# Forward pass through seven stages of mixers, expert lookup and feed-forward blocks

A Trainium2 kernel in Tile, and a series of changes to it. Each change is traced through the code, then its result is given.

The kernel keeps a 256 by 1024 activation `h` in SBUF and passes it through seven stages: `mix1`, `peer`, `ple`, `even`, `ffn0`, `odd` and `ffn1`. Most weights arrive by `nc.sync.dma_start`, are split into a high and a low `F32R` part, and are multiplied on the tensor engine by the three products of `mm3` into PSUM tiles of the pools `acc` and `smp`. `load_early` fetches the first weight chunks of the next stage into the list `early`, and `wload` takes the pair at its front whenever the list holds one. Work that can fill gaps is written as generators: `spread` registers one with a rate, `tick`, which `lin_m` and `proj_out` call after each weight chunk, advances it, and `finish` runs it to its end. Tile orders accesses to each tile from the order in which the code writes them, so the place where a generator is advanced decides which value a read sees.

## The inputs

The reference program's inputs, by name, type and shape:

~~~text
x: float32 [1, 256, 1024]
p: float32 [1, 1, 256, 256]
mix_norm: float32 [1, 1024]
w_in: float32 [1, 1024, 3352]
hg_lb_logits: float32 [2, 512]
hg_out_norm: float32 [1, 512]
nsa_q_norm: float32 [1, 64]
nsa_k_norm: float32 [1, 3, 64]
cmp_pe: float32 [1, 2, 32, 64]
cmp_w1: float32 [1, 2, 2048, 64]
cmp_w2: float32 [1, 2, 64, 64]
nsa_out_norm: float32 [1, 512]
w_out: float32 [1, 1024, 1024]
ffn_norm: float32 [1, 1024]
peer_wq: float32 [1, 1024, 2048]
peer_keys: float32 [1, 8, 2, 128, 128]
peer_u: float32 [1, 16384, 1024]
peer_v: float32 [1, 16384, 1024]
ple_proj: float32 [1, 256, 1024]
ple_gate_norm: float32 [1, 1024]
ple_gate_w: float32 [1, 1024, 1024]
mix_norm_g_2: float32 [2, 1024]
even_w_in_2: float32 [1, 1024, 3584]
sb_q_gain_2: float32 [1, 64]
sb_k_gain_2: float32 [1, 64]
ret_out_gain_2: float32 [1, 128]
even_w_out_2: float32 [1, 1024, 1024]
odd_w_in_2: float32 [1, 1024, 3088]
gla_w_alpha_2: float32 [1, 16, 512]
gla_b_alpha_2: float32 [1, 512]
gla_out_gain_2: float32 [1, 256]
odd_w_out_2: float32 [1, 1024, 1024]
ffn_norm_g_2: float32 [2, 1024]
ffn_w_up_2: float32 [2, 1024, 5632]
ffn_conv_w_2: float32 [2, 3, 2816]
ffn_conv_b_2: float32 [2, 2816]
ffn_w_down_2: float32 [2, 2816, 1024]
~~~

## The kernel

This version passes the check below. Parts that the changes do not touch are left out, as marked.

~~~python
import itertools
import math
from contextlib import ExitStack
import numpy as np
import concourse.bass as bass
import concourse.tile as tile
from concourse import mybir
F32 = mybir.dt.float32
F32R = mybir.dt.float32r
BF16 = mybir.dt.bfloat16
F16 = mybir.dt.float16
U32 = mybir.dt.uint32
AF = mybir.ActivationFunctionType
ALU = mybir.AluOpType
AX = mybir.AxisListType
P = 128
T = 256
D = 1024
KT = 8
EPS = 1e-6
NEG = -1e30
NKEY = 128
DFF = 2816
NF = DFF // P
VEC = {}
def _vec(name, n):
    VEC[name] = (sum(w for _, w in VEC.values()), n)
# ... lines 28 to 31 left out
NVEC = sum(w for _, w in VEC.values())
NSA_ORDER = [0, 4, 1, 5, 2, 6, 3, 7]
CST = ["ident", "iota", "seg_ref", "seg_cum", "seg_rest", "after", "before", "ones"]
WSCALE = 2.0 ** 14
AHEAD = 3
class Kern:
    def __init__(self, ctx, nc, tc, A):
        self.nc, self.tc, self.A = nc, tc, A
        pool = lambda name, bufs=1, **kw: ctx.enter_context(tc.tile_pool(name=name, bufs=bufs, **kw))
# ... lines 41 to 45 left out
        self.acc = pool("acc", 4, space=bass.MemoryType.PSUM)
        self.smp = pool("smp", 4, space=bass.MemoryType.PSUM)
        self.early, self.feed, self.deferred, self.spreading = [], [], [], []
    def consts(self):
        nc, A = self.nc, self.A
        self.c = {}
        self.h = self.res.tile([P, 2, D], F32, name="h")
        self.vec = self.cst.tile([P, NVEC], F32, name="vecs")
        self.mats(self.cst, 0, 2, nc.scalar)
        for g in range(2):
            for th in range(2):
                cs = slice(g * 512, (g + 1) * 512)
                (nc.scalar if g else nc.sync).dma_start(self.h[:, th, cs], A["x"][:, th, cs])
            if g == 0:
                nc.scalar.dma_start(self.vec, A["vecs"])
        self.load_early()
        self.mhalf = self.cst.tile([P, 1], F32, name="mhalf")
        nc.vector.memset(self.mhalf, -0.5)
        self.last_act = None
        self.log_exp_tables()
    def log_exp_tables(self):
        with ExitStack() as es:
            if self.last_act is not None:
                es.enter_context(self.tc.issue_after(self.last_act.ins))
            self.nc.scalar.preload_act_table_set("natural_log_exp_and_others")
    def mats(self, pool, lo, hi, eng=None):
        c = pool.tile([P, hi - lo, P], F32, name=f"cmat{lo}")
        (eng or self.nc.gpsimd).dma_start(c, self.A["cmat"][:, lo:hi, :])
        for i in range(lo, hi):
            self.c[CST[i]] = c[:, i - lo, :]
        return c
    def v(self, name, i=0, n=1):
        o = VEC[name][0]
        return self.vec[:, o + i:o + i + n]
    def accum(self):
        return self.acc.tile([P, 512], F32, name="acc", tag="acc")
    def ps(self):
        return self.smp.tile([P, 512], F32, name="sm", tag="sm")
    def wload(self, src, cols=1024, lo_eng=None):
        self.ahead(AHEAD)
        if self.early:
            return self.early.pop(0)
        return self.wload_now(src, cols, lo_eng)
    def ahead(self, n):
        while len(self.early) < n and self.feed:
            self.early.append(self.wload_now(*self.feed.pop(0)))
    def wload_now(self, src, cols=1024, lo_eng=None):
        nc = self.nc
        raw = self.wst.tile([P, 1024], F32, name="raw", tag="raw", bufs=4)[:, :cols]
        self.last_dma = nc.sync.dma_start(raw, src)
        hi = self.wst.tile([P, 1024], F32R, name="whi", tag="whi", bufs=3)
        lo = self.wst.tile([P, 1024], F32R, name="wlo", tag="wlo", bufs=3)
        nc.scalar.activation(hi[:, :cols], raw, AF.Copy)
        (lo_eng or nc.vector).tensor_tensor(lo[:, :cols], raw, hi[:, :cols].bitcast(F32), op=ALU.subtract)
        return hi, lo
    def load_early(self):
        A = self.A
        first = {"mix1": lambda: [A["w_in_m"][0, i] for i in range(2)], "peer": lambda: [A["peer_wq"][i] for i in range(2)],
                 "ple": lambda: [A["ple_proj"][i] for i in range(2)], "even": lambda: [A["even_in"][0, i] for i in range(2)],
                 "ffn0": lambda: [A["ffn_up"][0, 0, i] for i in range(2)], "ffn1": lambda: [A["ffn_up"][1, 0, i] for i in range(2)],
                 "odd": lambda: [A["odd_ga"], A["odd_in"][0, 0]]}
        if self.stage is not None:
            self.early = [self.wload_now(w, w.shape[-1], eng) for w, eng in zip(first[self.stage](), (self.nc.gpsimd, None))]
    def mm3(self, ps, a, b, start, stop):
        mm = self.nc.tensor.matmul
        mm(ps, a[0], b[0], start=start, stop=False)
        mm(ps, a[1], b[0], start=False, stop=False)
        mm(ps, a[0], b[1], start=False, stop=stop)
    def mm_chunk(self, accs, xs, w, ks, ncol, first, last, kb0=0):
        xh, xl = xs
        wh, wl = w
        for th in range(2):
            ts = slice(th * P, (th + 1) * P)
            for kk, k in enumerate(ks):
                cs = slice((kb0 + kk) * ncol, (kb0 + kk + 1) * ncol)
                self.mm3(accs[th], (xh[:, k, ts], xl[:, k, ts]), (wh[:, cs], wl[:, cs]),
                         first and kk == 0, last and kk == len(ks) - 1)
    def lin_m(self, xs, chunks, kbs, ncol, ahead_of_last=None):
        accs = [self.accum()[:, :ncol] for _ in range(2)]
        k = 0
        for c, (src, kb) in enumerate(zip(chunks, kbs)):
            w = self.wload(src, kb * ncol)
            if c == len(chunks) - 1 and ahead_of_last is not None:
                ahead_of_last()
            self.mm_chunk(accs, xs, w, range(k, k + kb), ncol, c == 0, c == len(chunks) - 1)
            k += kb
            self.tick()
        return accs
    def defer(self, chunks, fn):
        self.deferred.append([chunks, fn])
    def spread(self, gen, rate=1.0):
        self.spreading.append([gen, rate, 0.0])
    def tick(self):
# ... lines 139 to 151 left out
    def flush(self):
        while self.deferred:
            self.tick()
    def finish(self, gen):
        for _ in gen:
            pass
        self.unspread(gen)
    def unspread(self, gen):
        self.spreading = [g for g in self.spreading if g[0] is not gen]
    def lin_512(self, xs, w, g, ahead_of_last=None):
        return self.lin_m(xs, [w[g, c] for c in range(4)], [2] * 4, 512, ahead_of_last)
    def lin_s(self, xs, src, ps):
        self.lin_s_k(xs, self.wload(src), ps, range(KT))
# ... lines 165 to 173 left out
    def lin_s_pair(self, xs, srcs, pss):
        ws = [self.wload(src) for src in srcs]
        for ks in (range(4), range(4, 8)):
            for w, ps in zip(ws, pss):
                self.lin_s_k(xs, w, ps, ks)
    def new_xs(self):
        return [self.xs.tile([P, KT, T], F32R, name=n, tag=n) for n in ("xh", "xl")]
# ... lines 181 to 190 left out
    def diag(self, r, th):
        dg = self.small.tile([P, P], F32, name="diag", tag="diag", bufs=1)
        self.nc.vector.tensor_scalar(dg, self.c["ident"], r[:, th:th + 1], None, op0=ALU.mult)
        return dg
    def entry(self, g):
        nc = self.nc
        if self.next is None:
            return
        if g == 0:
            self.nx = self.new_xs()
            self.ss = self.small.tile([P, 2, 2], F32, name="ss", tag="ss")
        for k in range(4 * g, 4 * g + 4):
            ps = self.ps()
            for th in range(2):
                nc.tensor.transpose(ps[:, th * P:(th + 1) * P], self.h[:, th, k * P:(k + 1) * P], self.c["ident"])
            last = self.split(self.nx, k, slice(0, T), ps[:, :T], self.next)
        with self.tc.issue_after(last[0].ins):
            for th in range(2):
                junk = self.small.tile([P, 512], BF16, name="junk", tag="junk", bufs=1)
                nc.scalar.activation(junk, self.h[:, th, g * 512:(g + 1) * 512], AF.Square, accum_out=self.ss[:, th, g:g + 1])
        if g == 1:
            ss = self.ss
            s2 = self.small.tile([P, 2], F32, name="s2", tag="s2")
            r = self.small.tile([P, 2], F32, name="rstd", tag="rstd")
            n = self.small.tile([P, 2], F32, name="nrstd", tag="nrstd")
            nc.vector.tensor_tensor(s2, ss[:, :, 0], ss[:, :, 1], op=ALU.add)
            nc.vector.tensor_scalar(s2, s2, 1.0 / D, EPS, op0=ALU.mult, op1=ALU.add)
            nc.gpsimd.tensor_tensor(r, s2, self.mhalf.to_broadcast([P, 2]), op=ALU.pow)
            nc.vector.tensor_scalar(n, r, -1.0, None, op0=ALU.mult)
            self.rs = [r[:, th:th + 1] for th in range(2)]
            self.nrs = [n[:, th:th + 1] for th in range(2)]
            self.r2 = r
    def leave(self, th, g):
        if self.next is None:
            cs = slice(g * 512, (g + 1) * 512)
            self.nc.sync.dma_start(self.out[:, th, cs], self.h[:, th, cs])
    def rstd_rows(self, pool):
        nc = self.nc
        ones = pool.tile([P, P], F32, name="ones_sq")
# ... lines 230 to 233 left out
        bc = pool.tile([P, T], F32, name="rstd_rows")
        nc.scalar.activation(bc, ps[:, :T], AF.Copy)
        return bc
    def add_h(self, acc, th, g, scale=None):
        hs = self.h[:, th, g * 512:(g + 1) * 512]
        if scale is None:
            self.nc.vector.tensor_tensor(hs, acc, hs, op=ALU.add)
        else:
            self.nc.vector.scalar_tensor_tensor(hs, acc, scale, hs, op0=ALU.mult, op1=ALU.add)
    def proj_operand(self, pool):
        return [pool.tile([P, KT, T], F32R, name=n) for n in ("mxh", "mxl")]
    def proj_half(self, xs, mixed, half, gain):
        for k in range(4 * half, 4 * half + 4):
            ps = self.ps()
            for th in range(2):
                self.nc.tensor.transpose(ps[:, th * P:(th + 1) * P], mixed[:, th, k * P:(k + 1) * P], self.c["ident"])
            self.split(xs, k, slice(0, T), ps[:, :T], gain)
    def proj_out(self, xs, mixed, w, gain, rest):
        accs = [[self.accum() for _ in range(2)] for _ in range(2)]
        for n in range(2):
            if n == 1:
                self.finish(rest)
                self.proj_half(xs, mixed, 1, gain)
            for g in range(2):
                for c in range(2):
                    cc = 2 * n + c
                    wc = self.wload(w[g, cc])
                    if n == 1 and g == 1 and c == 1:
                        self.load_early()
                        self.entry(0)
                    self.mm_chunk(accs[g], xs, wc, (2 * cc, 2 * cc + 1), 512, n == 0 and c == 0, n == 1 and c == 1)
                    self.tick()
                if n == 1:
                    for th in range(2):
                        self.add_h(accs[g][th], th, g)
                        self.leave(th, g)
        self.entry(1)
    def head_rstd(self, src, n, d, p=P, tag="sq", scale=None):
        nc = self.nc
        sq = self.wk.tile([P, 512], F32, name="sq", tag=tag, bufs=2 if tag == "sq" else 1)
        nc.scalar.activation(sq[:p, :n * d], src, AF.Square, scale=1.0 if scale is None else scale)
        ss = self.small.tile([P, 16], F32, name="hss", tag="hss" + tag)
        nc.vector.tensor_reduce(ss[:p, :n], sq[:p, :n * d].rearrange("p (n d) -> p n d", n=n), axis=AX.X, op=ALU.add)
        r = self.small.tile([P, 16], F32, name="hrs", tag="hrs" + tag)
# ... lines 278 to 280 left out
    def sigmoid(self, out, src, neg):
        nc = self.nc
        nc.scalar.activation(out, src, AF.Exp, scale=neg)
        nc.scalar.activation(out, out, AF.Ln, bias=1.0)
        nc.scalar.activation(out, out, AF.Exp, scale=-1.0)
    def heads_T(self, acc, dst, th, gain):
        nc = self.nc
        r = self.head_rstd(acc, 8, 64, scale=self.rs[th])
        qn = self.wk.tile([P, 512], F32, name="qn", tag="w512")
        nc.vector.scalar_tensor_tensor(qn.rearrange("p (h d) -> p h d", h=8), acc.rearrange("p (h d) -> p h d", h=8), self.rs[th],
                                       r[:, :, None].to_broadcast([P, 8, 64]), op0=ALU.mult, op1=ALU.mult)
        def rest():
            ps = self.ps()
            for j in range(4):
                nc.tensor.transpose(ps[:, j * P:(j + 1) * P], qn[:, j * P:(j + 1) * P], self.c["ident"])
            nc.scalar.activation(dst[:, :, th * P:(th + 1) * P], ps.rearrange("p (j t) -> p j t", j=4), AF.Identity, scale=gain)
        self.defer(2 + th, rest)
    def mix1(self):
        nc, tc, A = self.nc, self.tc, self.A
        xs = self.nx
        with ExitStack() as es:
            mp = es.enter_context(tc.tile_pool(name="mix1", bufs=1))
            wk = self.wk = es.enter_context(tc.tile_pool(name="mix1w", bufs=3))
            cps = ExitStack()
            cp = cps.enter_context(tc.tile_pool(name="cmp", bufs=1))
            def const(pool, name, shape):
                t = pool.tile(shape, F32, name=name)
                nc.sync.dma_start(t, A[name])
                return t
            mixed = mp.tile([P, 2, D], F32, name="mixed")
            qg = mp.tile([P, 1], F32, name="qg")
            nc.vector.tensor_scalar(qg, self.v("nsa_q"), 0.125, None, op0=ALU.mult)
            qT = mp.tile([P, 4, T], F32, name="qT")
# ... lines 314 to 316 left out
            kT = mp.tile([P, 2, T], F32, name="kT")
            vsb = mp.tile([P, 2, 2, 2, 64], F32, name="vsb")
            accs = self.lin_512(xs, A["w_in_m"], 1)
            for th in range(2):
                r = self.head_rstd(accs[th][:, :256], 4, 64, scale=self.rs[th])
                kn = wk.tile([P, 512], F32, name="kn", tag="w512")
# ... lines 323 to 325 left out
                nc.scalar.activation(vsb[:, th].rearrange("p b g d -> p (b g d)"), accs[th][:, 256:512], AF.Identity,
                                     scale=self.rs[th])
                def rest(th=th, kn=kn):
                    ps = self.ps()
                    for b in range(2):
# ... lines 331 to 335 left out
            with tc.issue_after(self.last_dma.ins):
# ... lines 337 to 339 left out
                lbl = cp.tile([P, 2, 512], F32, name="lbl")
# ... lines 341 to 343 left out
            lb = mp.tile([P, 512], F32, name="lb")
            oml = mp.tile([P, 512], F32, name="oml")
            lm = cp.tile([P, 512], F32, name="lm")
            le = cp.tile([P, 2, 512], F32, name="le")
# ... lines 348 to 365 left out
            gates = mp.tile([P, 2, 3, 8], F32, name="gates")
# ... lines 367 to 373 left out
            kcT = mp.tile([P, 2, 16], F32, name="kcT")
            vblk = mp.tile([P, 8, 64], F32, name="vblk")
# ... lines 376 to 378 left out
            logf = mp.tile([P, 2, 512], F32, name="logf")
            key = mp.tile([P, 2, 512], F32, name="key")
# ... lines 381 to 384 left out
            hp_ = es.enter_context(tc.tile_pool(name="hg", bufs=1))
            nsa = self.nsa(wk, qT, kT, vsb, kcT, vblk, gates, bias, cbias, cmask, mixed)
            self.spread(nsa, 1.5)
            for th in range(2):
                fg = wk.tile([P, 512], F32, name="fg", tag="w512")
# ... lines 390 to 394 left out
            qs = hp_.tile([P, 2, 512], F32, name="qs")
            accs = self.lin_512(xs, A["w_in_m"], 3)
            for th in range(2):
                sg = wk.tile([P, 512], F32, name="sg", tag="w512")
                self.sigmoid(sg, accs[th], self.nrs[th])
                nc.vector.scalar_tensor_tensor(qs[:, th], accs[th], self.rs[th], sg, op0=ALU.mult, op1=ALU.mult)
            E1 = hp_.tile([P, 4, T], F32, name="E1")
            E2 = hp_.tile([P, 4, T], F32, name="E2")
            E3 = hp_.tile([P, 4, T], F32, name="E3")
            kin = hp_.tile([P, 2, 512], F32, name="kin")
            dl = hp_.tile([P, 4, 4], F32, name="dl")
# ... lines 406 to 425 left out
            vh = hp_.tile([P, 2, 512], F32, name="vh")
# ... lines 427 to 441 left out
    def gate(self, out, acc, th):
        nc = self.nc
        sg = self.wk.tile([P, 512], F32, name="gsg", tag="w512")
        self.sigmoid(sg, acc, self.nrs[th])
        nc.vector.scalar_tensor_tensor(out, acc, self.rs[th], sg, op0=ALU.mult, op1=ALU.mult)
# ... lines 447 to 454 left out
    def decayed_key(self, key, kin, E2, logd, th, ts):
# ... lines 456 to 458 left out
        er = self.wk.tile([P, 512], F32, name="er", tag="w512")
# ... lines 460 to 465 left out
    def compress(self, cp, accs, gates, w1, w2, pe, bmask, kcT, vblk):
        nc, wk = self.nc, self.wk
        X = cp.tile([P, 2, 2, 2, 16, 8], F32, name="cmpx")
        for th in range(2):
            self.sigmoid(gates[:, th].rearrange("p b h -> p (b h)"), accs[th][:, 256:280], self.nrs[th])
            ct = wk.tile([P, 512], F32, name="ct", tag="w512")
# ... lines 472 to 491 left out
        hx = wk.tile([64, 60], F32, name="hx", tag="hx")
        hu = wk.tile([64, 60], F32, name="hu", tag="hu")
# ... lines 494 to 500 left out
        hk = cp.tile([64, 2, 16], F32, name="hk")
        hv = cp.tile([64, 4, 2, 16], F32, name="hv")
# ... lines 503 to 512 left out
        kc = wk.tile([32, 2, 64], F32, name="kc", tag="kc")
# ... lines 514 to 525 left out
    def recurrence(self, pool, qe, ke, qi, kin, v, dl, dv, out, done):
        nc = self.nc
        W = 4 * dv
        nb = W // 512
        hb = 4 // nb
        S = []
        prev = None
        for c in range(3):
            th, r0 = c // 2, (c % 2) * 64
            s = pool.tile([P, W], F32, name=f"S{c}")
            for b in range(nb):
                ps = self.ps()
                for i in range(hb):
                    h = b * hb + i
                    nc.tensor.matmul(ps[:, i * dv:(i + 1) * dv], kin[r0:r0 + 64, th, h * P:(h + 1) * P],
                                     v[r0:r0 + 64, th, h * dv:(h + 1) * dv], start=True, stop=True)
                if prev is None:
                    nc.scalar.activation(s[:, b * 512:(b + 1) * 512], ps, AF.Copy)
                else:
                    for i in range(hb):
                        h = b * hb + i
                        nc.vector.scalar_tensor_tensor(s[:, h * dv:(h + 1) * dv], prev[:, h * dv:(h + 1) * dv],
                                                       dl[:, h, c:c + 1], ps[:, i * dv:(i + 1) * dv],
                                                       op0=ALU.mult, op1=ALU.add)
            prev = s
            S.append(s)
            yield
        aT = pool.tile([P, 2, 4, P], F32, name="aT")
        nc.gpsimd.memset(aT, 0.0)
        for th in range(2):
            ts = slice(th * P, (th + 1) * P)
            ps = self.ps()
            for h in range(4):
                nc.tensor.matmul(ps[:, h * P:(h + 1) * P], ke[:, h, ts], qe[:, h, ts], start=True, stop=True)
            nc.vector.copy_predicated(aT[:, th], self.c["seg_cum"].bitcast(U32)[:, None, :].to_broadcast([P, 4, P]),
                                      ps.rearrange("p (h t) -> p h t", h=4))
            yield
        for b in range(nb):
            for th in range(2):
                ps = self.ps()
                for i in range(hb):
                    h = b * hb + i
                    cs = slice(i * dv, (i + 1) * dv)
                    chunks = [c for c in (2 * th, 2 * th + 1) if c > 0]
                    nc.tensor.matmul(ps[:, cs], aT[:, th, h, :], v[:, th, h * dv:(h + 1) * dv], start=True, stop=False,
                                     skip_group_check=True)
                    for c in chunks:
                        r0 = (c % 2) * 64
                        nc.tensor.matmul(ps[r0:r0 + 64, cs], qi[:, h, c * 64:(c + 1) * 64], S[c - 1][:, h * dv:(h + 1) * dv],
                                         start=False, stop=c == chunks[-1], skip_group_check=True)
                r = self.head_rstd(ps, hb, dv)
                nc.vector.tensor_tensor(out[th][:, b * 512:(b + 1) * 512].rearrange("p (h d) -> p h d", h=hb),
                                        ps.rearrange("p (h d) -> p h d", h=hb),
                                        r[:, :, None].to_broadcast([P, hb, dv]), op=ALU.mult)
                if th == 1:
                    done.append(b)
                yield
    def nsa(self, wk, qT, kT, vsb, kcT, vblk, gates, bias, cbias, cmask, mixed):
# ... lines 584 to 586 left out
        def compressed(th):
            ts = slice(th * P, (th + 1) * P)
            sc = wk.tile([P, 8, 16], F32, name="sc", tag="sc")
# ... lines 590 to 593 left out
            mx = self.small.tile([P, 8], F32, name="cmx", tag="cmx")
# ... lines 595 to 598 left out
            rs = rss[th] = self.small.tile([P, 3, 8], F32, name="rs", tag="rs")
# ... lines 600 to 604 left out
            scT = wk.tile([P, P], F32, name="scT", tag="scT")
# ... lines 606 to 609 left out
            ocs = ocss[th] = wk.tile([P, 512], F32, name="ocs", tag="ocs")
            nc.scalar.activation(ocs, oc, AF.Copy)
            yield
        def head(th, s):
# ... lines 614 to 622 left out
            p = wk.tile([P, 2, T], F32, name="p", tag="p")
            nm = self.small.tile([P, 2], F32, name="nm", tag="nm")
# ... lines 625 to 634 left out
            pT = wk.tile([P, 2, 2, P], F32, name="pT", tag="pT")
# ... lines 636 to 653 left out
            if i == 3:
                ocs = ocss[th]
                hs = slice(4 * q4, 4 * q4 + 4)
                rq = self.small.tile([P, 3, 4], F32, name="rq", tag="rq")
# ... lines 658 to 660 left out
                t2 = wk.tile([P, 2, 4, 64], F32, name="t2", tag="t2")
# ... lines 662 to 681 left out
    def peer(self):
        nc, tc, A = self.nc, self.tc, self.A
        xs = self.nx
        HB = 64
# ... lines 686 to 689 left out
        with ExitStack() as es:
            g1p = es.enter_context(tc.tile_pool(name="g1", bufs=1))
            pp = es.enter_context(tc.tile_pool(name="peer", bufs=1))
            ohp = es.enter_context(tc.tile_pool(name="onehot", bufs=2))
            xn = [pp.tile([P, KT, T], F32R, name=n) for n in ("xnh", "xnl")]
            sT = pp.tile([P, 2, T], F32, name="sT")
            wp = pp.tile([P, 2, T], F16, name="wp")
            G = [(g1p.tile([P, HB, T], F32, name="G1"), 0)]
            def hidden(b):
                t, b0 = [g for g in G if g[1] <= b][-1]
                return t[:, b - b0, :]
            def up(b):
                ps = self.accum()
                self.lin_s(xn, A["peer_u"][b], ps[:, :T])
                nc.scalar.activation(hidden(b), ps[:, :T], AF.Gelu_apprx_tanh)
            with ExitStack() as es2:
                sp = es2.enter_context(tc.tile_pool(name="sel", bufs=1))
# ... lines 707 to 709 left out
            g2p = es.enter_context(tc.tile_pool(name="g2", bufs=1))
            G += [(self.xs.tile([P, KT, T], F32, name=n, tag=n), HB + 8 * i) for i, n in enumerate(("xh", "xl"))]
            G.append((g2p.tile([P, HB - 16, T], F32, name="G2"), HB + 16))
# ... lines 713 to 755 left out
    def select(self, sp, xs, xn, sT, wp):
        nc, A = self.nc, self.A
        keys = sp.tile([P, 16, P], F32, name="keysT")
        nc.gpsimd.dma_start(keys, A["peer_keys"])
        iota16 = self.c["iota"][:, :16]
        tv = sp.tile([P, 2, 16, 16], F32, name="tv")
        ti = sp.tile([P, 2, 16, 16], U32, name="ti")
        def top16(row, val, idx):
            for r in range(2):
                e = slice(r * 8, (r + 1) * 8)
                nc.vector.max(val[:, e], row)
                nc.vector.max_index(idx[:, e], val[:, e], row)
                if r == 0:
                    nc.vector.match_replace(row, val[:, e], row, -3e38)
        def top_keys(s, q4):
            for th in range(2):
                for i in range(4):
                    top16(s[:, th, i, :], tv[:, th, 4 * q4 + i], ti[:, th, 4 * q4 + i])
                    yield 1
        todo = iter(())
        for q4 in range(4):
            qT = sp.tile([P, 4, T], F32, name="pqT", tag="pqT", bufs=1)
# ... lines 778 to 790 left out
            s = sp.tile([P, 2, 4, P], F32, name="scores", tag="scores", bufs=3)
# ... lines 792 to 800 left out
            elif q4 < 3:
                for k in range(4 * q4 - 4, 4 * q4):
                    x = sp.tile([P, T], F32, name="xnorm", tag="xnorm", bufs=1)
# ... lines 804 to 810 left out
        outs = sp.tile([P, 2, 3, P], F32, name="outs")
        for th in range(2):
            tf = sp.tile([P, 8, 2, 16], F32, name="tf")
            nc.vector.tensor_copy(tf.rearrange("p h c k -> p (h c) k"), ti[:, th])
            yield 0.5
            bs = sp.tile([P, 8, 16], F32, name="bs")
            bi = sp.tile([P, 8, 16], U32, name="bi")
            for h in range(8):
                cand = sp.tile([P, 16, 16], F32, name="cand", tag="cand", bufs=3)
# ... lines 820 to 823 left out
            bu = sp.tile([P, 2, P], U32, name="bu")
            bf = sp.tile([P, 2, 8, 16], F32, name="bf")
# ... lines 826 to 831 left out
            for c in range(2):
                for q in range(4):
                    hs = slice(2 * q, 2 * q + 2)
                    eq = sp.tile([P, 2, 16, 16], F32, name="eq", tag="eq", bufs=2)
# ... lines 836 to 840 left out
                    yield 0.6
                    nc.vector.tensor_reduce(out3[:, c, 32 * q:32 * q + 32], eqf, axis=AX.X, op=ALU.add)
                    yield 0.6
            nc.vector.tensor_tensor(out3[:, 2].rearrange("p (h k) -> p h k", h=8), bs, bs[:, :, 0:1].to_broadcast([P, 8, 16]),
                                    op=ALU.subtract)
            yield 0.2
        nc.scalar.activation(outs[:, :, 2], outs[:, :, 2], AF.Exp)
        yield 0.2
        for th in range(2):
            out3 = outs[:, th]
            w = out3[:, 2].rearrange("p (h k) -> p h k", h=8)
            sm = self.small.tile([P, 8], F32, name="wsum", tag="wsum")
            nc.vector.tensor_reduce(sm, w, axis=AX.X, op=ALU.add)
            nc.vector.reciprocal(sm, sm)
            nc.vector.tensor_tensor(w, w, sm[:, :, None].to_broadcast([P, 8, 16]), op=ALU.mult)
            yield 0.6
            ps = self.ps()
            for i in range(3):
                nc.tensor.transpose(ps[:, i * P:(i + 1) * P], out3[:, i, :], self.c["ident"])
            ts = slice(th * P, (th + 1) * P)
            nc.scalar.activation(sT[:, :, ts], ps[:, :2 * P].rearrange("p (i t) -> p i t", i=2), AF.Copy)
            rest = sp.tile([P, P], F32, name="rest")
            nc.scalar.activation(wp[:, 0, ts], ps[:, 2 * P:3 * P], AF.Copy, scale=WSCALE)
            nc.vector.scalar_tensor_tensor(rest, ps[:, 2 * P:3 * P], WSCALE, wp[:, 0, ts], op0=ALU.mult, op1=ALU.subtract)
            nc.scalar.activation(wp[:, 1, ts], rest, AF.Copy)
            yield 1
    def combine(self, ohp, sT, wp, G, half):
        nc = self.nc
        NT = 4
        yield T // 8
        for t8 in range(T // 8):
            ps = self.ps()
            for q in range(2):
                t0 = t8 * 8 + q * NT
                a = ohp.tile([P, NT, 64], F16, name="oha", tag="oha")
                nc.vector.tensor_tensor(a, self.c["iota"][:, None, half * 64:(half + 1) * 64].to_broadcast([P, NT, 64]),
                                        sT[:, 0, t0:t0 + NT, None].to_broadcast([P, NT, 64]), op=ALU.is_equal)
                aw = ohp.tile([P, 2, NT, 64], F16, name="ohw", tag="ohw")
                nc.gpsimd.tensor_tensor(aw, a[:, None].to_broadcast([P, 2, NT, 64]),
                                        wp[:, :, t0:t0 + NT, None].to_broadcast([P, 2, NT, 64]), op=ALU.mult)
                b = ohp.tile([P, NT, P], F16, name="ohb", tag="ohb")
# ... lines 882 to 889 left out
                gv = g[:, :, t8 * 8:(t8 + 1) * 8].rearrange("p i t -> p t i")
                nc.vector.tensor_tensor(gv, ps.rearrange("p (t i) -> p t i", t=8)[:, :, i0:i0 + n], gv, op=ALU.mult)
            yield 1
    def ple_proj(self, pool):
        nc, A = self.nc, self.A
        pT = pool.tile([P, 2, T], F32, name="pT0")
        nc.gpsimd.dma_start(pT, A["pT"])
        ph = pool.tile([P, 2, T], F32R, name="ph")
        pl = pool.tile([P, 2, T], F32R, name="pl")
        nc.scalar.activation(ph, pT, AF.Copy)
        nc.vector.tensor_tensor(pl, pT, ph.bitcast(F32), op=ALU.subtract)
        out = pool.tile([P, 2, D], F32, name="pp")
        for g in range(2):
            accs = self.lin_m((ph, pl), [A["ple_proj"][g]], [2], 512)
            for th in range(2):
                nc.scalar.activation(out[:, th, g * 512:(g + 1) * 512], accs[th], AF.Copy)
        return out
    def ple(self):
        nc, tc, A = self.nc, self.tc, self.A
        with tc.tile_pool(name="ple", bufs=1) as pool, tc.tile_pool(name="plew", bufs=2) as wk:
            pp = self.ple_proj(pool)
            xs = self.nx
            def ahead():
                self.load_early()
                self.entry(0)
            for g in range(2):
                accs = self.lin_512(xs, A["ple_gate"], g, ahead if g else None)
                for th in range(2):
                    sg = wk.tile([P, 512], F32, name="psg", tag="psg")
                    self.last_act = nc.scalar.activation(sg, accs[th], AF.Sigmoid, scale=self.rs[th])
                    cs = slice(g * 512, (g + 1) * 512)
                    nc.vector.tensor_tensor(sg, sg, pp[:, th, cs], op=ALU.mult)
                    nc.vector.tensor_tensor(self.h[:, th, cs], self.h[:, th, cs], sg, op=ALU.add)
                    self.leave(th, g)
            self.entry(1)
    def even(self):
# ... lines 926 to 928 left out
        W = A["even_in"]
        with ExitStack() as es:
            mp = es.enter_context(tc.tile_pool(name="even", bufs=1))
            wk = self.wk = es.enter_context(tc.tile_pool(name="evenw", bufs=3))
            self.mats(mp, 5, 8)
            decay = mp.tile([P, 4, 384], F32, name="decay")
            nc.gpsimd.dma_start(decay, A["decay"])
            rope = mp.tile([P, 2, 2, P], F32, name="rope")
            nc.gpsimd.dma_start(rope, A["rope"])
            mixed = mp.tile([P, 2, D], F32, name="mixed2")
            qT = mp.tile([P, 4, T], F32, name="sqT")
            kT = mp.tile([P, 4, T], F32, name="skT")
            qg = mp.tile([P, 1], F32, name="sqg")
            nc.vector.tensor_scalar(qg, self.v("sb_q"), 0.125, None, op0=ALU.mult)
            for i, (dst, gn) in enumerate(((qT, qg), (kT, self.v("sb_k")))):
                accs = self.lin_512(xs, W, i)
                for th in range(2):
                    self.heads_T(accs[th], dst, th, gn)
            vs = mp.tile([P, 2, 512], F32, name="svs")
            accs = self.lin_512(xs, W, 2)
            for th in range(2):
                nc.scalar.activation(vs[:, th], accs[th], AF.Identity, scale=self.rs[th])
            self.flush()
            stick = self.stick(wk, qT, kT, vs, mixed)
            self.spread(stick, 1.0)
            rT = [mp.tile([P, 4, T], F32, name=n) for n in ("rqT", "rkT")]
            for i in range(2):
                accs = self.lin_512(xs, W, 3 + i)
                for th in range(2):
                    a3 = accs[th].rearrange("p (h u d) -> p h u d", h=4, u=2)
                    t1 = wk.tile([P, 512], F32, name="rt1", tag="w512")
                    t2 = wk.tile([P, 4, 2, 64], F32, name="rt2", tag="w512b", bufs=2)
                    nc.vector.scalar_tensor_tensor(t1.rearrange("p (h d) -> p h d", h=4),
                                                   accs[th].rearrange("p (h d) -> p h d", h=4), self.rs[th],
                                                   rope[:, th, 0][:, None, :].to_broadcast([P, 4, P]), op0=ALU.mult, op1=ALU.mult)
                    sn = rope[:, th, 1].rearrange("p (u d) -> p u d", u=2)
                    for u in range(2):
                        nc.vector.scalar_tensor_tensor(t2[:, :, u, :], a3[:, :, 1 - u, :], self.rs[th],
                                                       sn[:, u][:, None, :].to_broadcast([P, 4, 64]), op0=ALU.mult, op1=ALU.mult)
                    nc.gpsimd.tensor_tensor(t1, t1, t2.rearrange("p h u d -> p (h u d)"), op=ALU.add)
                    def rest(i=i, th=th, t1=t1):
                        ps = self.ps()
                        for h in range(4):
                            nc.tensor.transpose(ps[:, h * P:(h + 1) * P], t1[:, h * P:(h + 1) * P], self.c["ident"])
                        nc.scalar.activation(rT[i][:, :, th * P:(th + 1) * P], ps.rearrange("p (h t) -> p h t", h=4), AF.Copy)
                    self.defer(1 + th, rest)
            vr = mp.tile([P, 2, 512], F32, name="rvs")
            accs = self.lin_512(xs, W, 5)
            for th in range(2):
                nc.scalar.activation(vr[:, th], accs[th], AF.Identity, scale=self.rs[th])
            self.flush()
            sg = mp.tile([P, 2, 512], F32, name="rsg")
            ret = self.retention(wk, rT, vr, decay, sg, mixed)
            self.spread(ret, 1.0)
            px = self.proj_operand(mp)
            def ahead():
                self.finish(stick)
                self.proj_half(px, mixed, 0, "out_even")
# ... lines 987 to 990 left out
    def retention(self, wk, rT, vr, decay, sg, mixed):
        nc = self.nc
        o = []
        def head(h):
            sT = wk.tile([P, 384], F32, name="rsT", tag="rsT")
# ... lines 996 to 1014 left out
    def stick(self, wk, qT, kT, vs, mixed):
# ... lines 1016 to 1019 left out
        def head(h):
# ... lines 1021 to 1026 left out
            sp = wk.tile([P, 384], F32, name="sp", tag="sp")
# ... lines 1028 to 1030 left out
            l1 = wk.tile([P, 384], F32, name="l1", tag="l1")
            nc.vector.scalar_tensor_tensor(l1, z, 0.0, sp, op0=ALU.max, op1=ALU.add)
            lb = wk.tile([P, 384], F32, name="lbt", tag="lbt")
# ... lines 1034 to 1042 left out
            w = wk.tile([P, 384], F32, name="sw", tag="sw")
# ... lines 1044 to 1057 left out
    def odd(self):
# ... lines 1059 to 1062 left out
        with ExitStack() as es:
            mp = es.enter_context(tc.tile_pool(name="odd", bufs=1))
            wk = self.wk = es.enter_context(tc.tile_pool(name="oddw", bufs=3))
            self.mats(mp, 3, 5)
            wa = mp.tile([17, 512], F32, name="walpha")
            nc.gpsimd.dma_start(wa, A["walpha"])
            mixed = mp.tile([P, 2, D], F32, name="mixed3")
            wh, wl = self.wload(A["odd_ga"], 128)
            ga = self.ps()
            for k in range(KT):
                cs = slice(k * 16, (k + 1) * 16)
                mm = nc.tensor.matmul
                mm(ga[:16, :T], wh[:, cs], xh[:, k, :], start=k == 0, stop=False)
                mm(ga[:16, :T], wh[:, cs], xl[:, k, :], start=False, stop=False)
                mm(ga[:16, :T], wl[:, cs], xh[:, k, :], start=False, stop=k == KT - 1)
            gaT = mp.tile([17, T], F32, name="gaT")
            nc.vector.memset(gaT, 1.0)
            nc.vector.tensor_tensor(gaT[:16], ga[:16, :T], self.rstd_rows(mp)[:16], op=ALU.mult)
            la = mp.tile([P, 2, 512], F32, name="la")
            for th in range(2):
                ps = self.ps()
                nc.tensor.matmul(ps, gaT[:, th * P:(th + 1) * P], wa, start=True, stop=True)
                sp = wk.tile([P, 512], F32, name="lsp", tag="w512")
                nc.scalar.activation(sp, ps, AF.Abs)
                nc.scalar.activation(sp, sp, AF.Exp, scale=-1.0)
                nc.scalar.activation(sp, sp, AF.Ln, bias=1.0)
                nc.vector.scalar_tensor_tensor(la[:, th], ps, 0.0, sp, op0=ALU.min, op1=ALU.subtract)
                nc.vector.tensor_scalar(la[:, th], la[:, th], 1.0 / 16.0, None, op0=ALU.mult)
            key = mp.tile([P, 2, 512], F32, name="gkey")
            accs = self.lin_512(xs, A["odd_in"], 0)
            for th in range(2):
                nc.scalar.activation(key[:, th], accs[th], AF.Identity, scale=self.rs[th])
            qs = mp.tile([P, 2, 512], F32, name="gqs")
            accs = self.lin_512(xs, A["odd_in"], 1)
            for th in range(2):
                nc.scalar.activation(qs[:, th], accs[th], AF.Identity, scale=self.rs[th])
            E1 = mp.tile([P, 4, T], F32, name="gE1")
            E2 = mp.tile([P, 4, T], F32, name="gE2")
            kin = mp.tile([P, 2, 512], F32, name="gkin")
            dl = mp.tile([P, 4, 4], F32, name="gdl")
            def decays():
                for th in range(2):
                    ts = slice(th * P, (th + 1) * P)
                    ps = self.ps()
                    for h in range(4):
# ... lines 1108 to 1117 left out
            dec = decays()
            self.spread(dec)
            v = mp.tile([P, 2, D], F32, name="gv")
            for g in range(2):
                accs = self.lin_512(xs, A["odd_in"], 2 + g)
                for th in range(2):
                    nc.scalar.activation(v[:, th, g * 512:(g + 1) * 512], accs[th], AF.Identity, scale=self.rs[th])
            self.finish(dec)
            done = []
            rec = self.recurrence(mp, E1, E2, E1, kin, v, dl, 256, [mixed[:, th] for th in range(2)], done)
            self.spread(rec, 1.2)
            sg = mp.tile([P, 2, D], F32, name="osg")
            px = self.proj_operand(mp)
            def gated():
                for g in range(2):
                    while g not in done:
                        next(rec)
                        yield
                    cs = slice(g * 512, (g + 1) * 512)
                    for th in range(2):
                        nc.vector.tensor_tensor(mixed[:, th, cs], mixed[:, th, cs], sg[:, th, cs], op=ALU.mult)
                    yield g
            rest = gated()
            def ahead():
                self.unspread(rec)
                while next(rest) != 0:
                    pass
                self.proj_half(px, mixed, 0, "out_odd")
            for g in range(2):
                accs = self.lin_512(xs, A["odd_in"], 4 + g, ahead if g else None)
                for th in range(2):
                    self.gate(sg[:, th, g * 512:(g + 1) * 512], accs[th], th)
            self.spread(rest)
            self.proj_out(px, mixed, A["odd_out"], "out_odd", rest)
    def ffn(self, l):
        nc, tc, A = self.nc, self.tc, self.A
        xs = self.nx
        LAG = 2
        with tc.tile_pool(name=f"ffn{l}", bufs=LAG + 2) as wk, tc.tile_pool(name=f"ffnc{l}", bufs=1) as fc:
            act = {}
            held = []
            for f in range(NF + LAG):
                if f < NF:
                    if f == 0:
                        u, v = [self.accum()[:, :T] for _ in range(2)]
                        self.lin_s_pair(xs, [A["ffn_up"][l, f, i] for i in range(2)], (u, v))
                        rows = self.rstd_rows(fc)
                    else:
                        ps = self.ps()
                        u, v = ps[:, :T], ps[:, T:]
                        self.lin_s(xs, A["ffn_up"][l, f, 0], u)
                        self.lin_s(xs, A["ffn_up"][l, f, 1], v)
                    w = lambda j: self.v(f"cw{l}", 3 * f + j)
                    un = wk.tile([P, T], F32, name="un", tag="un")
                    nc.vector.tensor_tensor(un, u, rows, op=ALU.mult)
                    u = un
                    y = wk.tile([P, T], F32, name="y", tag="y")
                    nc.scalar.activation(y, u, AF.Identity, scale=w(2), bias=self.v(f"cb{l}", f))
                    nc.vector.scalar_tensor_tensor(y[:, 1:], u[:, :T - 1], w(1), y[:, 1:], op0=ALU.mult, op1=ALU.add)
                    nc.vector.scalar_tensor_tensor(y[:, 2:], u[:, :T - 2], w(0), y[:, 2:], op0=ALU.mult, op1=ALU.add)
                    self.last_act = nc.scalar.activation(y, y, AF.Silu)
                    nc.gpsimd.tensor_tensor(y, y, rows, op=ALU.mult)
                    nc.vector.tensor_tensor(y, v, y, op=ALU.mult)
                    ah = wk.tile([P, T], F32R, name="ah", tag="ah")
                    nc.scalar.activation(ah, y, AF.Copy)
                    al = wk.tile([P, T], F32R, name="al", tag="al")
                    nc.vector.tensor_tensor(al, y, ah.bitcast(F32), op=ALU.subtract)
                    act[f] = (ah, al)
                b = f - LAG
                if b >= 0:
                    if b == 0:
                        acc = [[self.accum() for _ in range(2)] for _ in range(2)]
                    ah, al = act.pop(b)
                    held.append(((ah, al), self.wload(A["ffn_down"][l, b]), b == 0))
                    if b < NF - 2 or b == NF - 1:
                        self.mm_rows(acc, held, b == NF - 1)
STAGES = ("mix1", "peer", "ple", "even", "ffn0", "odd", "ffn1")
GAIN = {"mix1": "mix_norm", "peer": "ffn_norm", "ple": "ple_norm", "even": "mix_g0", "ffn0": "ffn_g0", "odd": "mix_g1",
        "ffn1": "ffn_g1"}
def body(nc, tc, A, out, stages=STAGES):
    with ExitStack() as ctx:
# ... lines 1199 to 1204 left out
        for i, s in enumerate(stages):
            k.stage = stages[i + 1] if i + 1 < len(stages) else None
            k.next = GAIN.get(k.stage)
            if s.startswith("ffn"):
# ... lines 1209 to 1211 left out
def _m(w, cols=512, kb=2):
    K, N = w.shape
    return w.reshape(K // (P * kb), kb, P, N // cols, cols).transpose(3, 0, 2, 1, 4).reshape(N // cols, K // (P * kb), P, kb * cols)
def _s(w):
    K, N = w.shape
    return w.reshape(K // P, P, N // P, P).transpose(2, 1, 0, 3).reshape(N // P, P, K)
def _f(vec):
    return vec.reshape(-1, P).T
# ... lines 1220 to 1230 left out
    def nb(tt, nk):
        d = (np.arange(tt, tt + P)[:, None] - np.arange(nk)[None, :]).astype(f)
        return np.where(d[:, None] >= 0, -slopes[None, :, None] * d[:, None], f(NEG))
# ... lines 1234 to 1305 left out
def kernel(**inputs):
# ... lines 1307 to 1310 left out
    A = {n: nc.dram_tensor(f"in_{n}", a.shape, F32, kind="ExternalInput").ap() for n, a in arrays.items()}
    out = nc.dram_tensor("out", (P, 2, D), F32, kind="ExternalOutput").ap()
# ... lines 1313 to 1317 left out
~~~

## The check

Each version is built for the chip and then run in the instruction-level simulator with its race detector on. The run must end, and the outputs must be finite and agree with the reference within bounds. A version can fail by a data race (a PSUM bank conflict among them), a semaphore race, a deadlock, NaN or inf, wrong values, a read of memory that it has not written, or a refusal by the build. The simulator fills memory that was never written with NaN and refuses most reads of bytes that still belong to an earlier tile. Tile gives a tile its slot at its first write; tiles of one tag take their slots in the order in which the code first writes them, while other ready work may be reordered; a deadlock over slots is found when the kernel is built.

## Change 1, to the kernel above

~~~diff
--- before.py
+++ after.py
@@ -1125,7 +1125,7 @@
             self.finish(dec)
             done = []
             rec = self.recurrence(mp, E1, E2, E1, kin, v, dl, 256, [mixed[:, th] for th in range(2)], done)
-            self.spread(rec, 1.2)
+            self.spread(rec, 1.6)
             sg = mp.tile([P, 2, D], F32, name="osg")
             px = self.proj_operand(mp)
             def gated():
@@ -1147,7 +1147,6 @@
                 accs = self.lin_512(xs, A["odd_in"], 4 + g, ahead if g else None)
                 for th in range(2):
                     self.gate(sg[:, th, g * 512:(g + 1) * 512], accs[th], th)
-            self.spread(rest)
             self.proj_out(px, mixed, A["odd_out"], "out_odd", rest)
     def ffn(self, l):
         nc, tc, A = self.nc, self.tc, self.A
~~~

The change raises the rate at which `rec` is spread from 1.2 to 1.6 and removes `self.spread(rest)`, leaving `rest` to `finish` in `proj_out`. Two things are to be checked: whether `tick`, `unspread` and `gated()` handle `rec` correctly at whatever step it has reached when `ahead()` runs, and whether the second half of `mixed` is gated by `sg` before `proj_half` transposes it.

`recurrence` with `dv` 256 yields nine times (3 + 2 + 4) and appends 1 to `done` before the ninth. Seven ticks precede `ahead()`, four for `g` = 0 and three for `g` = 1; at rate 1.6 they offer 11.2 steps, so `rec` has run out and `done` is [0, 1]. `gated()` tests `while g not in done` before `next(rec)`, so it never steps a finished generator, and at any earlier step the same loop would drive `rec` on. `unspread` filters by identity, so an absent `rec` changes nothing. A generator that ends inside a tick is not new: the starting kernel spreads `rest` with three steps left over the four ticks of `proj_out` at `n` = 0.

After `ahead()`, `rest` stands at its yield of 0 and no tick holds it. `gate` writes columns 512 to 1023 of `sg` for both `th` before `proj_out` is called. There `self.finish(rest)` multiplies half 1 of `mixed`, and `self.proj_half(xs, mixed, 1, gain)` comes on the next line, so the transposes read gated values.

Verdict: it passes the check.

Result: the version passed the check.

## Change 2, to the kernel above

~~~diff
--- before.py
+++ after.py
@@ -890,36 +890,33 @@
                 gv = g[:, :, t8 * 8:(t8 + 1) * 8].rearrange("p i t -> p t i")
                 nc.vector.tensor_tensor(gv, ps.rearrange("p (t i) -> p t i", t=8)[:, :, i0:i0 + n], gv, op=ALU.mult)
             yield 1
-    def ple_proj(self, pool):
-        nc, A = self.nc, self.A
-        pT = pool.tile([P, 2, T], F32, name="pT0")
-        nc.gpsimd.dma_start(pT, A["pT"])
-        ph = pool.tile([P, 2, T], F32R, name="ph")
-        pl = pool.tile([P, 2, T], F32R, name="pl")
-        nc.scalar.activation(ph, pT, AF.Copy)
-        nc.vector.tensor_tensor(pl, pT, ph.bitcast(F32), op=ALU.subtract)
-        out = pool.tile([P, 2, D], F32, name="pp")
-        for g in range(2):
-            accs = self.lin_m((ph, pl), [A["ple_proj"][g]], [2], 512)
-            for th in range(2):
-                nc.scalar.activation(out[:, th, g * 512:(g + 1) * 512], accs[th], AF.Copy)
-        return out
     def ple(self):
         nc, tc, A = self.nc, self.tc, self.A
         with tc.tile_pool(name="ple", bufs=1) as pool, tc.tile_pool(name="plew", bufs=2) as wk:
-            pp = self.ple_proj(pool)
+            pT = pool.tile([P, 2, T], F32, name="pT0")
+            nc.gpsimd.dma_start(pT, A["pT"])
+            px = [pool.tile([P, 2, T], F32R, name=n) for n in ("ph", "pl")]
+            nc.scalar.activation(px[0], pT, AF.Copy)
+            nc.vector.tensor_tensor(px[1], pT, px[0].bitcast(F32), op=ALU.subtract)
+            pp = pool.tile([P, 2, 512], F32, name="pp")
             xs = self.nx
             def ahead():
                 self.load_early()
                 self.entry(0)
+            accs = self.lin_m(px, [A["ple_proj"][0]], [2], 512)
+            for th in range(2):
+                nc.scalar.activation(pp[:, th], accs[th], AF.Copy)
             for g in range(2):
-                accs = self.lin_512(xs, A["ple_gate"], g, ahead if g else None)
+                accs = self.lin_512(xs, A["ple_gate"], g)
+                sg = pool.tile([P, 2, 512], F32, name=f"psg{g}")
                 for th in range(2):
-                    sg = wk.tile([P, 512], F32, name="psg", tag="psg")
-                    self.last_act = nc.scalar.activation(sg, accs[th], AF.Sigmoid, scale=self.rs[th])
-                    cs = slice(g * 512, (g + 1) * 512)
-                    nc.vector.tensor_tensor(sg, sg, pp[:, th, cs], op=ALU.mult)
-                    nc.vector.tensor_tensor(self.h[:, th, cs], self.h[:, th, cs], sg, op=ALU.add)
+                    self.last_act = nc.scalar.activation(sg[:, th], accs[th], AF.Sigmoid, scale=self.rs[th])
+                if g == 1:
+                    accs = self.lin_m(px, [A["ple_proj"][1]], [2], 512, ahead)
+                cs = slice(g * 512, (g + 1) * 512)
+                for th in range(2):
+                    nc.vector.tensor_tensor(sg[:, th], sg[:, th], accs[th] if g else pp[:, th], op=ALU.mult)
+                    nc.vector.tensor_tensor(self.h[:, th, cs], self.h[:, th, cs], sg[:, th], op=ALU.add)
                     self.leave(th, g)
             self.entry(1)
     def even(self):
~~~

The change folds `ple_proj` into `ple`, computing its first half before the gate projections and its second half after them, with `ahead` moved to that last product. Two things are to be checked: whether the four `acc` slots are released in time for the second `ple_proj` product's accumulators, and whether each pair that `wload` pops from `early` holds the weights of the `src` requested in the new order.

`accum()` hands out four slots, each a `[P, 512]` F32 tile; the Trainium skill's page "PSUM — Partial Sum Buffer" gives that as one bank. The first `lin_m` takes two, which the copies into `pp` release. The gates of `g` = 0 take the other two, read only by the `AF.Sigmoid` activations. The gates of `g` = 1 reuse the first two, and the second `ple_proj` product reuses those of `g` = 0. Every release depends on earlier reads, so the slots suffice.

`wload` returns `self.early.pop(0)` whenever `early` holds a pair and never compares it with `src`. The `"ple"` entry of `first` lists `A["ple_proj"][i] for i in range(2)`, two pairs of 1024 columns. The new order calls `wload` for `ple_proj[0]`, then for `ple_gate[0, 0]`. The first pop is right; the second gives `ple_proj[1]` to the gate.

`mm_chunk` multiplies `xs` blocks 0 and 1 by it without complaint, because both chunks have 2 × 512 columns. The gate for columns 0 to 511 of `h` sums 256 of its 1024 terms with foreign weights, for both `th`. `ple_proj[1]` is loaded afresh later, so the values are finite and wrong.

Verdict: it gives wrong values.

Result: the version gave wrong values.

~~~text
output 0 (1, 256, 1024): relative error 6.384e-01 (under 2e-2 is asked for); farthest at (0, 1, 73): -31.756744384765625 for 17.03249168395996
~~~

## Change 3, to the kernel above

~~~diff
--- before.py
+++ after.py
@@ -101,7 +101,7 @@
     def load_early(self):
         A = self.A
         first = {"mix1": lambda: [A["w_in_m"][0, i] for i in range(2)], "peer": lambda: [A["peer_wq"][i] for i in range(2)],
-                 "ple": lambda: [A["ple_proj"][i] for i in range(2)], "even": lambda: [A["even_in"][0, i] for i in range(2)],
+                 "ple": lambda: [A["ple_proj"][0], A["ple_gate"][0, 0]], "even": lambda: [A["even_in"][0, i] for i in range(2)],
                  "ffn0": lambda: [A["ffn_up"][0, 0, i] for i in range(2)], "ffn1": lambda: [A["ffn_up"][1, 0, i] for i in range(2)],
                  "odd": lambda: [A["odd_ga"], A["odd_in"][0, 0]]}
         if self.stage is not None:
~~~

The change makes `load_early` prefetch `ple_proj[0]` and `ple_gate[0, 0]` for the `ple` stage, in place of the two `ple_proj` chunks. Two things are to be checked: whether the pairs in `early` stand in the order in which `ple_proj` and `ple` call `wload`, and whether each prefetched `whi` and `wlo` is written over all the columns that `mm_chunk` reads from it.

`wload` returns `self.early.pop(0)` whenever the list holds a pair; `src` is used only when the list is empty. `ple` begins with `pp = self.ple_proj(pool)`, whose loop asks for `A["ple_proj"][0]` and then `A["ple_proj"][1]`. Only after that does `lin_512` ask for `A["ple_gate"]`. With the new entry `early` holds `ple_proj[0]`, then `ple_gate[0, 0]`. The second request, for `ple_proj[1]`, therefore pops the gate chunk. `early` is then empty, so the request for `ple_gate[0, 0]` loads that chunk a second time, and `ple_proj[1]` is never read.

`load_early` passes `w.shape[-1]` to `wload_now`, which writes that many columns of `whi` and `wlo`. Both chunks are two blocks of 512, and `mm_chunk` with `ks` of two reads columns 0 to 1023. Every column read is written, so nothing is refused.

The product of `(ph, pl)` with gate weights fills `out[:, th, 512:1024]`. `ple` multiplies these columns by the sigmoid and adds them to `h`, and every later stage computes from that `h`. The output is finite and wrong.

Verdict: it gives wrong values.

Result: the version gave wrong values.

~~~text
output 0 (1, 256, 1024): relative error 8.652e-01 (under 2e-2 is asked for); farthest at (0, 111, 36): -42.222328186035156 for 15.067602157592773
~~~
